# A change to a kernel

A Trainium2 kernel in Tile. Each change is traced through the code before it is run; then its result is given, and at the end why.

## The inputs

From the reference program:

~~~python
D_MODEL = 2048
BATCH = 1
SEQ = 256
DEPTH = 1
HEAD_DIM = 128
N_Q_HEADS = 8
N_KV_HEADS = 2
Q_GROUP = N_Q_HEADS // N_KV_HEADS
ATTN_W = N_Q_HEADS * HEAD_DIM
KV_W = N_KV_HEADS * HEAD_DIM
Q_BLOCK = 128
ROPE_AXIS_DIM = HEAD_DIM // 2
ROPE_THETA = 10000.0
GRID_W = 64
CONV_W = D_MODEL // 2
CONV_K = 3
OFF_Q = 0
OFF_K = OFF_Q + ATTN_W
OFF_V = OFF_K + KV_W
OFF_CH = OFF_V + KV_W
OFF_CB = OFF_CH + CONV_W
OFF_CC = OFF_CB + CONV_W
OFF_GA = OFF_CC + CONV_W
OFF_GC = OFF_GA + D_MODEL
W_IN = OFF_GC + D_MODEL
PEER_HEADS = 8
PEER_N_KEYS = 128
PEER_N_EXPERTS = PEER_N_KEYS * PEER_N_KEYS
PEER_DK = 256
PEER_HALF = PEER_DK // 2
PEER_TOPK = 16
PEER_CHUNK = 128
PLE_DIM = 256
EPS = 1e-6
N_HEADS = 16
HEAD_DIM_2 = D_MODEL // N_HEADS
N_KV_GROUPS = 4
GROUP_SIZE = N_HEADS // N_KV_GROUPS
Q_DIM = N_HEADS * HEAD_DIM_2
KV_DIM = N_KV_GROUPS * HEAD_DIM_2
CMP_LEN = 32
CMP_STRIDE = 16
SEL_BLOCK = 64
SEL_TOPN = 16
WINDOW = 512
Q_BLOCK_2 = 64
SSM_CH = D_MODEL
SSM_GROUP = 16
def setup_inputs(seed=0):
    out = dict(first_inputs(seed))
    for name, value in second_inputs(seed + 1).items():
        if name != "x":
            out[name + "_2"] = value
    return out
def setup_inputs(seed=0):
    import zlib
    import numpy as np
    out = dict(_drawn_inputs(seed))
    spreads = {}
    factors = {'g_q': 6.424,
     'g_k': 6.157,
     'g_ple': 6.447,
     'g_mix_2': 8.0,
     'pe_ck_2': 8.0,
     'pe_cv_2': 7.503,
     'a_re_2': 64.0,
     'a_im_2': 38.624,
     'log_dt_2': 49.064,
     'b_re_2': 55.752,
     'b_im_2': 53.944,
     'c_re_2': 54.504,
     'c_im_2': 56.408,
     'b_glu_2': 41.147,
     'g_mlp_2': 4.19,
     'g_final_2': 7.187}
    for name, (base, spread) in spreads.items():
        noise = np.random.default_rng([zlib.crc32(name.encode()), seed]).standard_normal(out[name].shape)
        drawn = base * np.exp(spread * noise) if base else spread * noise
        out[name] = __import__('jax').numpy.asarray(drawn.astype(out[name].dtype))
    for name, factor in factors.items():
        out[name] = (out[name] * factor).astype(out[name].dtype)
    return out
~~~

## The kernel

This version passes the check below. Parts that the changes do not touch are left out, as marked.

~~~python
import math
from collections import deque
from contextlib import ExitStack
import numpy as np
import concourse.bass as bass
import concourse.tile as tile
from concourse import mybir
F32 = mybir.dt.float32
# ... lines 9 to 14 stand in the diff
PSUM = bass.MemoryType.PSUM
DRAM = bass.MemoryType.DRAM
T = 256
D = 2048
KT = 16
EPS = 1e-6
JBS = [56, 40, 32]
NEG_BIG = -3.0e38
# ... lines 23 to 29 stand in the diff
def _blocks_f(w):
    k, m = w.shape
    return np.ascontiguousarray(w.reshape(k // 128, 128, m // 128, 128).transpose(2, 1, 0, 3)).reshape(m // 128, 128, k)
def _blocks_t(w, n=512):
    k, m = w.shape
# ... lines 35 to 37 left out
def layout(i):
# ... lines 39 to 48 left out
    ch, cb, cc = (_blocks_f(w[:, 1536 + 1024 * j:1536 + 1024 * (j + 1)]) for j in range(3))
    o["w_conv"] = np.stack([ch, cc, cb], axis=1).reshape(24, 128, 2048)
# ... lines 51 to 58 left out
    col = np.tile(np.arange(64), rows).astype(f)
    inv = (f(10000.0) ** (-np.arange(0, 64, 2, dtype=f) / f(64))).astype(f)
    ar, ac = row[:, None] * inv[None], col[:, None] * inv[None]
# ... lines 62 to 77 left out
    part = lambda c0, n: _blocks_f(w[:, c0:c0 + n])
# ... lines 79 to 110 left out
class K:
    def __init__(self, ctx, tc, I, out, dbg=None, NH=14):
        self.tc, self.nc, self.I, self.out, self.dbg = tc, tc.nc, I, out, dbg
        ep = lambda **k: ctx.enter_context(tc.tile_pool(**k))
        self.cst = ep(name="cst", bufs=1)
# ... lines 116 to 118 left out
        self.ps = ep(name="ps", bufs=1, space=PSUM)
        self.dr = ep(name="dr", bufs=1, space=DRAM)
        self.V = tc.nc.vector
        self.MM = tc.nc.tensor.matmul
        self.bg, self.lazy = deque(), deque()
        self.credit = 0.0
    def act(self, o, i, f=AF.Copy, **k):
        return self.nc.scalar.activation(o, i, f, **k)
    def h(self, shape, dt=F32, name="h"):
        return self.hp.tile(shape, dt, tag="H", name=name)
    LONG = ("rstd", "acc", "cond")
    NT = {"T0": 6, "T1": 4, "T2": 4, "A2": 2, "P2": 4, "S2": 2, "S1": 2, "pc": 2}
    OWN = {"uh": "A2", "p1": "P2", "p2": "P2", "hh": "P2", "ijT": "S2", "gT": "S1", "bp": "S2", "cp": "S1", "pc": "pc"}
    def t1(self, name, bufs=2, shape=(128, T), dt=F32):
        n = int(np.prod(shape[1:])) * 4
        if name in ("ca", "cb"):
            return self.tp.tile(list(shape), dt, tag=name, name=name, bufs=2 if name == "ca" else 3)
        if name in self.LONG:
            return self.tp.tile(list(shape), dt, tag=name, name=name, bufs=1)
        tag = self.OWN.get(name) or ("T0" if n <= 512 else "T1" if n <= 1024 else "T2")
        return self.tp.tile(list(shape), dt, tag=tag, name=name, bufs=self.NT[tag])
    def pst(self, name="ps"):
        return self.ps.tile([128, 2, T], F32, tag="ps", name=name, bufs=3)
    def pmt(self, name="pm"):
        return self.ps.tile([128, 512], F32, tag="pm", name=name, bufs=4)
    def dma(self, o, i):
        return self.nc.sync.dma_start(o, i)
    def task(self, cost, fn):
        self.bg.append((cost, fn))
    def later(self, cost, fn):
        self.lazy.append((cost, fn))
    def pop(self):
        cost, fn = (self.bg or self.lazy).popleft()
# ... lines 152 to 158 stand in the diff
        while self.bg or (both and self.lazy):
            self.pop()
        self.credit = max(self.credit, 0.0)
    def dma_w(self, o, i):
        return self.nc.sync.dma_start(o, i)
    def show(self, name, ap):
        if self.dbg and name in self.dbg:
            self.dma(self.dbg[name], ap)
    def const(self, name, shape=None, dt=F32):
        src = self.I[name]
        t = self.cst.tile(list(shape or src.shape), dt, name="c_" + name)
        self.dma(t, src)
        return t
    def x_out(self):
# ... lines 173 to 200 stand in the diff
        self.act(dst[:, 0], src)
        self.V.tensor_sub(dst[:, 1], src, dst[:, 0].bitcast(F32))
    def split_scaled(self, dst, src, scale):
        self.act(dst[:, 0], src, AF.Copy, scale=scale)
        self.V.scalar_tensor_tensor(dst[:, 1], src, scale, dst[:, 0].bitcast(F32), op0=OP.mult, op1=OP.subtract)
    def hl_alloc(self, nk, name="hl"):
        ts = []
        def get(k):
            while len(ts) <= k // 4:
                ts.append(self.h([128, 4, 2, T], F32R, name=name))
            return ts[k // 4][:, k % 4]
        return get
    def mm_f(self, ps, w, hl, nk, c0=0, k0=0, start=True, stop=True):
        for k in range(nk):
            hi, lo = w(c0 + k * 128, 128)
            x = hl(k0 + k)
            self.MM(ps, lhsT=hi, rhs=x, start=start and k == 0, stop=False, skip_group_check=True)
            self.MM(ps[:, 1], lhsT=lo, rhs=x[:, 0], start=False, stop=stop and k == nk - 1, skip_group_check=True)
    def gemm_f(self, src, hl, nk=KT):
# ... lines 220 to 225 stand in the diff
            self.act(a, ps[:, 0])
            if out is None:
# ... lines 228 to 245 stand in the diff
        for i, s in enumerate(srcs):
            self.nc.tensor.transpose(pm[:, i * 128:(i + 1) * 128], s, self.ident)
        self.act(dst, pm[:, :n * 128].rearrange("p (n t) -> p n t", n=n))
    def bcast_load(self, name, src_row, n, tile_=None):
        t = tile_ if tile_ is not None else self.cst.tile([128, n], F32, name=name)
        self.dma(t, bass.AP(tensor=src_row.tensor, offset=src_row.offset, ap=[[0, 128], [1, n]]))
        return t
    def setup(self):
        nc, V = self.nc, self.V
        self.x = [self.h([128, 8, T], F32, name="x") for _ in range(2)]
        self.xk = lambda k: self.x[k // 8][:, k % 8]
        self.ones = self.cst.tile([128, 128], F32, name="ones")
        V.memset(self.ones, 1.0)
        self.gcols = self.const("gcols")
# ... lines 260 to 280 stand in the diff
                kv = self.h([128, 2, 512], F32, "kv")
            pt = [self.pst("pt") for _ in range(2)]
            for kb in range(4):
                if c == 0:
                    xs = self.x[kb // 2][:, 4 * (kb % 2):4 * (kb % 2) + 4]
                    self.dma(xs, I["xT"][:, 4 * kb:4 * kb + 4])
                w = self.wload(I["w_qkv"][c * 4 + kb], pieces=2 if c == 0 else 1)
                for kk in range(4):
                    k = kb * 4 + kk
                    if c == 0:
# ... lines 291 to 300 stand in the diff
                act(rt, pm[:, :2])
            for tt in range(2):
                dst = kv[:, tt] if c == 2 else qz[:, tt, c * 512:(c + 1) * 512]
                act(dst, pt[tt].rearrange("p a b -> p (a b)"), AF.Copy, scale=rt[:, tt:tt + 1])
            if c == 0:
                self.dma(self.ada, I["b_ada"])
                hl = self.hl_alloc(KT, "hhl")
                for k in range(KT):
                    t = self.t1("cb", 3)
                    V.scalar_tensor_tensor(t, self.xk(k), self.g(0, k), rstd, op0=OP.mult, op1=OP.mult)
                    self.split(hl(k), t)
# ... lines 312 to 315 left out
                self.dma(rope, I["rope"])
# ... lines 317 to 325 left out
        ohl = self.hl_alloc(8, "ohl")
        rs = self.t1("rsh", 1, (128, 2, 10))
        def head_norm():
            ssq = self.t1("ssq", 1, (128, 2, 10))
            for tt in range(2):
# ... lines 331 to 337 stand in the diff
            z = src.rearrange("p (n d) -> p n d", n=n)
            V.tensor_mul(a, z, tab[:, tt, j][:, None, :].to_broadcast([128, n, 128]))
            for hf in range(2):
                for ax in range(2):
                    o = slice(ax * 64 + hf * 32, ax * 64 + hf * 32 + 32)
                    i = slice(ax * 64 + (1 - hf) * 32, ax * 64 + (1 - hf) * 32 + 32)
                    V.tensor_mul(b[:, :, o], z[:, :, i], tab[:, tt, j + 1, o][:, None, :].to_broadcast([128, n, 32]))
            V.tensor_add(a, a, b)
            V.tensor_mul(a, a, rs[:, tt, h0:h0 + n, None].to_broadcast([128, n, 128]))
# ... lines 347 to 351 left out
        def head(hd):
            g = hd // 4
            pm = self.pmt("psc").rearrange("p (a s) -> p a s", a=2)
            for qt in range(2):
                self.MM(pm[:, qt], lhsT=qT[:, hd, qt * 128:(qt + 1) * 128], rhs=kT[:, g], start=True, stop=True)
# ... lines 357 to 361 left out
            for qt in range(2):
                act(pr[:, qt], pm[:, qt], AF.Exp, bias=mx[:, qt:qt + 1], scale=sc, accum_out=sm[:, qt:qt + 1])
            V.reciprocal(sm, sm)
# ... lines 365 to 369 left out
            po = self.pmt("po")[:, :T]
            for sh in range(2):
                self.MM(po, lhsT=kv[:, sh, 256 + g * 128:256 + (g + 1) * 128], rhs=pT[:, sh], start=sh == 0, stop=sh == 1)
            self.split(ohl(hd), po)
        self.task(1.0, head_norm)
        for tt in range(2):
# ... lines 376 to 382 left out
        for m in range(8):
            a = self.comb(self.gemm_f(I["w_conv"][3 * m], hl))
            self.tick(2.0)
            b = self.comb(self.gemm_f(I["w_conv"][3 * m + 1], hl))
            self.tick(2.0)
# ... lines 388 to 392 left out
            act(c, up[:, 1:T + 1], AF.Copy, scale=convw[:, m, 1:2])
            V.scalar_tensor_tensor(c, up[:, 0:T], convw[:, m, 0:1], c, op0=OP.mult, op1=OP.add)
            V.scalar_tensor_tensor(c, up[:, 2:T + 2], convw[:, m, 2:3], c, op0=OP.mult, op1=OP.add)
            b = self.comb(self.gemm_f(I["w_conv"][3 * m + 2], hl))
            V.tensor_mul(c, c, b)
            self.split(chl(m), c)
            self.tick(1.0)
        mhl = self.hl_alloc(KT, "mhl")
        for m in range(KT):
            sg = []
            for j in range(2):
                s = self.comb(self.gemm_f(I["w_gate"][3 * m + j], hl))
                o = self.t1("sg", 3)
                act(o, s, AF.Sigmoid)
                sg.append(o)
                self.tick(1.2)
            w = self.wload(I["w_gate"][3 * m + 2])
            ys = []
            for j, src in enumerate((ohl, chl)):
                ps = self.pst()
                self.mm_f(ps, w, src, 8, c0=1024 * j)
                y = self.comb(ps)
                V.tensor_mul(sg[j], sg[j], y)
# ... lines 416 to 430 stand in the diff
        hi, lo = w(c0, n)
        for tt in range(2):
            o = pt[tt].rearrange("p a b -> p (a b)")[:, :n]
            s = slice(tt * 128, (tt + 1) * 128)
            self.MM(o, lhsT=x[:, 0, s], rhs=hi, start=start, stop=False, skip_group_check=True)
            self.MM(o, lhsT=x[:, 0, s], rhs=lo, start=False, stop=False, skip_group_check=True)
            self.MM(o, lhsT=x[:, 1, s], rhs=hi, start=False, stop=stop, skip_group_check=True)
# ... lines 438 to 445 stand in the diff
        self.dma(subk, I["subk"])
        sco = [self.h([128, 16, 128], F32, "sco") for _ in range(2)]
        pm = None
        for hp in range(16):
            o = self.comb(self.gemm_f(I["w_pq"][hp], qhl))
            q = self.t1("qp", 2)
            V.tensor_mul(q, o, rstd)
            if hp % 4 == 0:
                pm = [self.pmt("psc") for _ in range(2)]
            for tt in range(2):
                self.MM(pm[tt][:, hp % 4 * 128:(hp % 4 + 1) * 128], lhsT=q[:, tt * 128:(tt + 1) * 128], rhs=subk[:, hp], start=True, stop=True)
                if hp % 4 == 3:
                    act(sco[tt][:, hp - 3:hp + 1], pm[tt].rearrange("p (n d) -> p n d", n=4))
            t = self.t1("xg", 2)
            V.scalar_tensor_tensor(t, self.xk(hp), self.g(1, hp), rstd, op0=OP.mult, op1=OP.mult)
            self.split(uhl(hp), t)
            self.tick(1.0 if hp < 12 else 0.0)
        for tt in range(2):
# ... lines 464 to 467 left out
        for b, nb in enumerate(JBS):
            gel = []
            for j in range(nb):
                if j % 8 == 0:
                    gel.append(self.h([128, 8, T], F32, "gel"))
                o = self.comb(self.gemm_f(I["peer_u"][j0 + j], uhl))
                act(gel[j // 8][:, j % 8], o, AF.Gelu)
                self.tick(U_TICK[b > 0])
            if b == 0:
                self.flush()
                ya = [self.h([128, D], F32, "ya") for _ in range(2)]
            last = b == len(JBS) - 1
            for dh in range(2):
                pm = lambda: self.pmt("pv").rearrange("p (a b) -> p a b", a=2)
                pt = [self.pst("pv")] + [pm() if dh else self.pst("pv") for _ in range(2)] + [pm()]
                pt = [pt[:2], pt[2:]]
                for j in range(nb):
                    g = gel[j // 8][:, j % 8]
                    if dh == 0:
                        if j % 8 == 0:
                            gt = self.h([128, 16, 8, 16], F32, "gt")
                            self.dma(gt.rearrange("p c j t -> p c (j t)"),
# ... lines 490 to 493 left out
                    if j % 2 == 0:
                        w = self.wload(I["peer_v"][:, j0 + j:j0 + j + 2, dh * 1024:(dh + 1) * 1024],
                                       view=lambda d: d.rearrange("p (j c) -> p j c", j=2))
                    for tt in range(2):
                        s = slice(tt * 128, (tt + 1) * 128)
                        for part, ws in ((0, (0, 1)), (1, (0,))):
                            for wi in ws:
                                for dc in range(2):
                                    o = pt[tt][dc].rearrange("p a b -> p (a b)")
                                    self.MM(o, lhsT=hh[:, part, s], rhs=w(j % 2 * 1024 + dc * 512, 512)[wi],
                                            start=j == 0 and part == 0 and wi == 0,
                                            stop=j == nb - 1 and part == 1, skip_group_check=True)
                    self.tick(V_TICK[dh])
                    if last and dh and j == 12:
                        self.ple_load(0)
                with self.tc.high_priority(2 * PRI):
                    for tt in range(2):
                        for dc in range(2):
                            dst = ya[tt][:, dh * 1024 + dc * 512:dh * 1024 + (dc + 1) * 512]
                            src = pt[tt][dc].rearrange("p a b -> p (a b)")
                            if b == 0:
                                act(dst, src)
                            else:
# ... lines 517 to 524 stand in the diff
                    if dh:
                        self.flush()
                        self.ple_proj()
            if b == 0:
                self.queue_params()
            j0 += nb
        for i in range(2):
            self.show(f"x2_{i}", self.x[i])
    def x2_tile(self, m, ya):
        pm = self.pmt("px")
        for tt in range(2):
# ... lines 536 to 542 stand in the diff
        ij = self.t1("ijT", 1, (128, 2, T))
        ijg = [ij[:, 0], ij[:, 1], self.t1("gT")]
        self.gd = self.dr.tile([16, 128, 2048], F32, name="gd")
        B = [{}, {}]
        def alloc(tt):
# ... lines 548 to 550 left out
        def level1(tt, hp):
            sv, si = B[tt]["sv"], B[tt]["si"]
            src = sco[tt][:, hp]
            s2 = self.t1("s2", 2, (128, 128))
            V.max(sv[:, hp, 0:8], src)
            V.max_index(si[:, hp, 0:8], sv[:, hp, 0:8], src)
            V.match_replace(s2, sv[:, hp, 0:8], src, NEG_BIG)
            V.max(sv[:, hp, 8:16], s2)
            V.max_index(si[:, hp, 8:16], sv[:, hp, 8:16], s2)
        def cands(tt):
# ... lines 561 to 563 left out
            V.tensor_tensor(b["cand"], sv[:, 0::2, :, None].to_broadcast([128, 8, 16, 16]),
                            sv[:, 1::2, None, :].to_broadcast([128, 8, 16, 16]), op=OP.add)
            b["tv"] = self.t1("tv", 1, (128, 8, 16))
            b["tp"] = self.t1("tpo", 1, (128, 8, 16), U32)
        def level2(tt, hd):
            b = B[tt]
            tv, tp = b["tv"], b["tp"]
            src = b["cand"][:, hd].rearrange("p a b -> p (a b)")
            s2 = self.t1("s3", 2)
            V.max(tv[:, hd, 0:8], src)
            V.max_index(tp[:, hd, 0:8], tv[:, hd, 0:8], src)
            V.match_replace(s2, tv[:, hd, 0:8], src, NEG_BIG)
            V.max(tv[:, hd, 8:16], s2)
            V.max_index(tp[:, hd, 8:16], tv[:, hd, 8:16], s2)
        def softmax(tt):
# ... lines 579 to 581 left out
            V.tensor_tensor(tv, tv, mx[:, :, None].to_broadcast([128, 8, 16]), op=OP.subtract)
            act(tv, tv, AF.Exp)
            V.tensor_reduce(mx, tv, axis=AX.X, op=OP.add)
# ... lines 585 to 610 left out
        gs = {}
# ... lines 612 to 643 left out
    def queue_ada(self, j0, j1, fin):
        V, I, act = self.V, self.I, self.act
        box = {}
# ... lines 647 to 650 left out
        def gemv(kq, j):
# ... lines 652 to 654 left out
            for e in range(4):
                v = w[:, e * 512:(e + 1) * 512]
                V.scalar_tensor_tensor(v, v, 1.0, box["c"], op0=OP.mult, op1=OP.mult, accum_out=s[:, e:e + 1])
            V.tensor_add(self.ada[:, 4 * j:4 * j + 4], self.ada[:, 4 * j:4 * j + 4], s)
        def scale(e):
            s = self.ada[:, 48 * e + 16:48 * e + 32]
            V.scalar_tensor_tensor(self.gs[:, e], s, 1.0, self.gcols[:, 3 + e], op0=OP.add, op1=OP.mult)
        for kq in range(4):
            self.later(0.1, lambda kq=kq: start(kq))
            for j in range(j0, j1):
                self.later(2.5, lambda kq=kq, j=j: gemv(kq, j))
        if fin is not None:
            self.later(0.3, lambda: scale(fin))
    def ple_load(self, half):
        V, I, act = self.V, self.I, self.act
        if half == 0:
            pT = self.t1("pT", 2, (128, 2, T))
            self.dma(pT, I["pT"])
            self.php = [self.t1("php", 1, (128, 2, T), F32R) for _ in range(2)]
            for k in range(2):
                self.split(self.php[k], pT[:, k])
            self.plp = []
        wp = self.h([128, 8, 2, 128], F32, "wp")
        self.dma(wp.rearrange("p a b c -> p (a b c)"), I["w_ple"][half])
        self.wq = [self.h([128, 8, 2, 128], F32R, "wq") for _ in range(2)]
        act(self.wq[0], wp)
        V.tensor_sub(self.wq[1], wp, self.wq[0].bitcast(F32))
    def ple_proj(self):
        self.plp.append(self.h([128, 8, T], F32, "plp"))
        for m in range(0, 8, 2):
            pm = self.pst("pp")
            for e in range(2):
                for k in range(2):
                    wh, wl = (w[:, m + e, k] for w in self.wq)
                    x = self.php[k]
                    for n, (w, xx) in enumerate(((wl, x[:, 0]), (wh, x[:, 1]), (wh, x[:, 0]))):
                        self.MM(pm[:, e], lhsT=w, rhs=xx, start=k == 0 and n == 0, stop=k == 1 and n == 2, skip_group_check=True)
            self.act(self.plp[-1][:, m:m + 2], pm)
# ... lines 693 to 713 stand in the diff
    def queue_params(self):
        nc, V, I, act = self.nc, self.V, self.I, self.act
        self.s5m = self.cst.tile([128, 64], F32, name="s5m")
        self.s5k = self.cst.tile([128, 2, 64], F32, name="s5k")
        self.ed = self.dr.tile([KT, 128, 4, 512], F32, name="ed")
        box = {}
        def start():
            t = self.h([128, 2, 16, 64], F32, "pw")
            box["pw"] = t[:, 0].rearrange("p (c l) n -> p c l n", c=2)
            self.scr = lambda n: t[:, 1, 8 * (n[0] == "g") + int(n[1])]
        def params():
            prm = self.t1("prm", 1, (128, 3, 64))
            self.dma(prm, I["s5p"])
            pw = box["pw"]
# ... lines 728 to 742 left out
            V.reciprocal(den, den)
            V.tensor_scalar(lr, lr, -1.0, None, op0=OP.add)
# ... lines 745 to 747 left out
            V.tensor_mul(self.s5k[:, 0], a, den)
# ... lines 749 to 751 left out
            V.tensor_mul(self.s5k[:, 1], a, den)
        def powers():
            pw = box["pw"]
# ... lines 755 to 762 left out
        def table(p0):
            S = {}
            def low():
# ... lines 766 to 770 left out
                for l in range(6):
                    n = 1 << l
                    for c in range(2):
                        V.tensor_tensor(uv[:, c, :, :, :n], e[:, :, :, :n],
                                        box["pw"][:, c, l, p0:p0 + 2, None, None].to_broadcast([128, 2, 2, n]), op=OP.mult)
                    V.tensor_sub(e[:, :, 0, n:2 * n], uv[:, 0, :, 0, :n], uv[:, 1, :, 1, :n])
                    V.tensor_add(e[:, :, 1, n:2 * n], uv[:, 0, :, 1, :n], uv[:, 1, :, 0, :n])
            def scale(l):
                n = 1 << l
                for q in range(2):
                    act(S["uv"][:, 0, q, :, :n], S["e"][:, q, :, :n], AF.Copy, scale=box["pw"][:, 1, l, p0 + q:p0 + q + 1])
            def add(l):
                n = 1 << l
                e, uv = S["e"], S["uv"]
                for q in range(2):
                    pr = box["pw"][:, 0, l, p0 + q:p0 + q + 1]
                    for c, op in ((0, OP.subtract), (1, OP.add)):
                        V.scalar_tensor_tensor(e[:, q, c, n:2 * n], e[:, q, c, :n], pr, uv[:, 0, q, 1 - c, :n], op0=OP.mult, op1=op)
                if l == 7:
                    self.dma(self.ed[p0 // 4, :, p0 % 4:p0 % 4 + 2], S["t"][:, 0].rearrange("p (q x) -> p q x", q=2))
            return low, scale, add
        self.later(0.1, start)
        self.later(8.0, params)
# ... lines 794 to 809 stand in the diff
        for p0 in range(0, 66, 2):
            if prev:
                self.later(0.6, lambda t=prev: (t[2](6), t[1](7)))
            cur = table(p0) if p0 < 64 else None
            if cur:
                self.later(1.9, lambda t=cur: (t[0](), t[1](6)))
            if prev:
                self.later(0.9, lambda t=prev: t[2](7))
            prev = cur
    def s5_exp(self, out, x):
        V = self.V
# ... lines 821 to 824 left out
        V.tensor_scalar(n, c, 1.4426950408889634, magic, op0=OP.mult, op1=OP.add)
        V.tensor_scalar(n, n, magic, None, op0=OP.subtract)
        V.scalar_tensor_tensor(r, n, -0.693359375, c, op0=OP.mult, op1=OP.add)
        V.scalar_tensor_tensor(r, n, 2.12194440054690583e-4, r, op0=OP.mult, op1=OP.add)
        co = [1.0 / math.factorial(k) for k in range(9)]
        V.tensor_scalar(p, r, co[8], co[7], op0=OP.mult, op1=OP.add)
        for k in range(6, -1, -1):
            V.tensor_mul(p, p, r)
            V.tensor_scalar(p, p, co[k], None, op0=OP.add)
        V.tensor_scalar(n1, n, 0.5, magic, op0=OP.mult, op1=OP.add)
        V.tensor_scalar(n1, n1, magic, None, op0=OP.subtract)
        V.tensor_sub(n, n, n1)
        for e in (n1, n):
            i = t("e5").bitcast(mybir.dt.int32)
            V.tensor_scalar(e, e, 127.0, 8388608.0, op0=OP.add, op1=OP.mult)
# ... lines 840 to 842 left out
    def s5_sincos(self, so, co, th):
        V = self.V
# ... lines 845 to 847 left out
        V.tensor_scalar(k, th, 2.0 / math.pi, magic, op0=OP.mult, op1=OP.add)
        V.tensor_scalar(k, k, magic, None, op0=OP.subtract)
        rest, first = math.pi / 2, True
        for bits in (8, 8, 8, 8, 24):
# ... lines 852 to 854 left out
            V.scalar_tensor_tensor(r, k, -piece, th if first else r, op0=OP.mult, op1=OP.add)
            first = False
        V.tensor_mul(z, r, r)
        V.tensor_scalar(s, z, 2.7557319e-6, -1.9841270e-4, op0=OP.mult, op1=OP.add)
        for cf in (8.3333333e-3, -1.6666667e-1):
            V.tensor_mul(s, s, z)
            V.tensor_scalar(s, s, cf, None, op0=OP.add)
# ... lines 862 to 864 left out
        V.tensor_scalar(c, z, -2.7557319e-7, 2.4801587e-5, op0=OP.mult, op1=OP.add)
        for cf in (-1.3888889e-3, 4.1666667e-2, -0.5):
            V.tensor_mul(c, c, z)
            V.tensor_scalar(c, c, cf, None, op0=OP.add)
        V.tensor_mul(c, c, z)
        V.tensor_scalar(c, c, 1.0, None, op0=OP.add)
        V.tensor_scalar(q, k, 0.25, -0.375, op0=OP.mult, op1=OP.add)
        V.tensor_scalar(q, q, magic, None, op0=OP.add)
        V.tensor_scalar(q, q, magic, None, op0=OP.subtract)
        V.scalar_tensor_tensor(q, q, -4.0, k, op0=OP.mult, op1=OP.add)
        V.tensor_scalar(od, q, 1.0, None, op0=OP.is_equal)
        V.tensor_scalar(w, q, 3.0, None, op0=OP.is_equal)
        V.tensor_add(od, od, w)
        ev = k
        V.tensor_scalar(ev, od, -1.0, 1.0, op0=OP.mult, op1=OP.add)
# ... lines 880 to 886 left out
        V.tensor_scalar(w, w, 1.0, None, op0=OP.add)
        V.tensor_mul(so, r, w)
        V.tensor_scalar(w, q, 1.0, None, op0=OP.is_equal)
        V.tensor_scalar(z, q, 2.0, None, op0=OP.is_equal)
        V.tensor_add(w, w, z)
        V.tensor_scalar(w, w, -2.0, 1.0, op0=OP.mult, op1=OP.add)
# ... lines 893 to 906 stand in the diff
    def s5_stages(self, kt, u, ys):
        nc, V, I, act = self.nc, self.V, self.I, self.act
        uh = self.t1("uh", 2, (128, 2, T), F32R)
        self.split(uh, u)
        act(ys(kt), u, AF.Copy, scale=self.g(7, kt))
        et = self.h([128, 4, 2, T], F32, "et2")
        self.dma(et.rearrange("p q c t -> p q (c t)"), self.ed[kt])
        b = self.t1("b", 2, (128, 2, 128))
        self.dma(b, I["s5b"][kt])
        m = self.t1("bp", 2, (128, 2, 2, 128), F32R)
        bp = [m[:, j] for j in range(2)]
        cp = self.t1("cp", 2, (128, 4, 2, 32))
        self.dma(cp.rearrange("p q r n -> p (q r n)"), self.cd[kt])
# ... lines 920 to 922 left out
        def inputs(q):
            rows = slice(32 * q, 32 * q + 32)
            pb = S[q] = self.pmt("pb").rearrange("p (c t) -> p c t", c=2)
            for r in range(2):
                for n, (i, j) in enumerate(((0, 0), (0, 1), (1, 0))):
                    self.MM(pb[:, r], lhsT=bp[i][rows, r], rhs=uh[rows, j], start=n == 0, stop=n == 2)
        def scan(q):
            pb, e, g = S[q], et[:, q], 4 * kt + q
            er, ei = (e[:, j:j + 1, :].to_broadcast([128, 2, T]) for j in range(2))
# ... lines 932 to 937 left out
            for r in range(2):
                V.tensor_tensor_scan(p1[:, r], self.s5m[:, g:g + 1].to_broadcast([128, T]), p1[:, r], 0.0, op0=OP.mult, op1=OP.add)
# ... lines 940 to 944 left out
        def outputs(q):
            if q == 0:
                S["py"] = self.ps.tile([128, T], F32, tag="py", name="py", bufs=1)
# ... lines 948 to 951 left out
                V.tensor_add(y, y, S["py"])
                act(y, y, AF.Gelu_apprx_tanh)
        return inputs, scan, outputs
    def compress(self, kcv):
        nc, V, I, act = self.nc, self.V, self.I, self.act
# ... lines 957 to 959 left out
        def stage(e, lh):
# ... lines 961 to 970 left out
            for l in range(16):
                o = 16 * lh
                bl = self.t1("bl", 4, (128, 4, 15))
                src = kcv[:, 4 * e:4 * e + 4, o + l:o + l + 225:16]
# ... lines 975 to 991 left out
        V, act = self.V, self.act
# ... lines 993 to 995 left out
        pm = self.pmt("psc")
# ... lines 997 to 1006 left out
        V.tensor_reduce(mx, v, axis=AX.X, op=OP.max)
        V.tensor_tensor(v, v, bc(mx), op=OP.subtract)
        act(v, v, AF.Exp)
        V.tensor_tensor(v, v, self.cmask[:, 1, :, None, :].to_broadcast([128, 2, 4, 15]), op=OP.mult)
        V.tensor_reduce(mx, v, axis=AX.X, op=OP.add)
# ... lines 1012 to 1014 left out
        V.tensor_tensor(v, v, bc(mx), op=OP.mult)
        return pc
    def nsa_stages(self, qh, ksw, vsw, vc, pc, gn):
        nc, V, act = self.nc, self.V, self.act
# ... lines 1019 to 1021 left out
        def scores(hd, br):
            q, kt = qh(hd), ksw[:, 4 * br + hd // 4]
# ... lines 1024 to 1064 left out
    def block2_mix(self):
        nc, V, I, act = self.nc, self.V, self.I, self.act
        hl = self.norm_mod(0, "u1")
# ... lines 1068 to 1071 left out
        ys = lambda m: yt[m // 8][:, m % 8]
        kcv = self.h([128, 8, T], F32, "kcv")
# ... lines 1074 to 1094 left out
        def gates():
            ps = self.pst()
# ... lines 1097 to 1116 left out
        def gb(m):
            def go():
                if m % 8 == 0:
                    sgb.append(self.h([128, 8, T], F32, "sgb"))
                o = self.comb(self.gemm_f(I["w2_gb"][m], hl))
                act(sgb[m // 8][:, m % 8], o, AF.Sigmoid)
            return go
        work = [fm(I["w2_kcv"], m, kcv[:, m]) for m in range(8)]
# ... lines 1125 to 1134 left out
        for i, w in enumerate(work):
            if n < KT and len(blocks) >= U_STEP * n:
                blocks.append(("u", n))
                n += 1
            pos.append(len(blocks))
            blocks.append(("w", w))
        at = [[] for _ in range(len(blocks) + 1)]
        def put(t, fn):
            at[min(int(t), len(blocks))].append((t, fn))
        box = {}
        kc, vc, cst = self.compress(kcv)
        for j, fn in enumerate(cst):
# ... lines 1147 to 1151 left out
        for j, (h, br) in enumerate(steps):
# ... lines 1153 to 1156 left out
            put(t + 1, lambda h=h, br=br: pr(h, br))
            put(t + 2, lambda h=h, br=br: va(h, br))
            t += NSA_STEP
        st5 = {}
        for p in range(64):
# ... lines 1162 to 1176 stand in the diff
        yhl = self.hl_alloc(KT, "yhl")
        for k in range(KT):
            self.split(yhl(k), ys(k))
        mhl = self.hl_alloc(KT, "m2")
        for m in range(KT):
            y = ys(m)
            V.tensor_mul(y, y, sgb[m // 8][:, m % 8])
            o = self.comb(self.gemm_f(I["w_glu"][m], yhl))
            act(o, o, AF.Sigmoid, bias=self.g(6, m))
# ... lines 1186 to 1216 stand in the diff
                for e in range(2):
                    self.mm_f(ps, self.wload(I["w_down"][m, 2 * half + e]), rl, KT, k0=16 * e, start=e == 0, stop=e == 1)
# ... lines 1219 to 1232 stand in the diff
        self.peer()
        self.ple()
        self.block2_mix()
        self.mlp()
def build(tc, I, out, dbg=None):
    with ExitStack() as ctx:
        K(ctx, tc, I, out, dbg).run()
def kernel(**inputs):
# ... lines 1241 to 1244 left out
    aps = {n: nc.dram_tensor("in_" + n, v.shape, mybir.dt.from_np(v.dtype), kind="ExternalInput").ap()
# ... lines 1246 to 1251 left out
    return np.ascontiguousarray(y.transpose(2, 1, 0)).reshape(1, T, D)
~~~

## The check

Each version is built for the chip and then run in the instruction-level simulator with its race detector on. The run must end, and the outputs must be finite and agree with the reference within bounds. A version can fail by a data race, a semaphore race, a deadlock, NaN or inf, wrong values, a read of memory that it has not written, or a refusal by the build. The simulator fills memory that was never written with NaN and refuses most reads of bytes that still belong to an earlier tile. Tile gives a tile its slot at its first write; tiles of one tag take their slots in the order in which the code first writes them, while other ready work may be reordered; a deadlock over slots is found when the kernel is built. The race detector takes semaphore waits and drains, with what follows from them, as order. Queue order serves between TensorE's matmuls and transposes, except in the row-tile case below; on another engine it does not order a compute instruction's write after an earlier compute instruction's read, whatever the distance. It also counts as data races, when nothing orders them, two engines on one PSUM bank and 32-partition quadrant, reads included; two matmuls from different row tiles of one tiling mode into one bank and quadrant; and two Pool instructions in which different Q7 cores both read or both write the same 16 partitions, the cores being counted from each operand's start partition. A wait on an engine's compute instruction covers its earlier compute instructions. Most reads of SBUF or PSUM bytes last written under another tensor's name are refused, padding included.

## Change 1, to the kernel above

~~~diff
--- before.py
+++ after.py
@@ -9,6 +9,7 @@
 F32R = mybir.dt.float32r
 BF16 = mybir.dt.bfloat16
 U32 = mybir.dt.uint32
+I32 = mybir.dt.int32
 AF = mybir.ActivationFunctionType
 OP = mybir.AluOpType
 AX = mybir.AxisListType
@@ -23,7 +24,8 @@
 PRI = 5000
 U_STEP = 5.1
 NSA_STEP = 1.4
-GLU_TICK = 1.6
+GLU_TICK = 1.4
+MLP_TICK = 1.5
 LAZY_TICK = 1.7
 U_TICK = (3.3, 1.2)
 V_TICK = (0.4, 0.6)
@@ -152,7 +154,10 @@
         self.credit -= cost
         fn()
     def tick(self, us):
-        self.credit = min(self.credit + (us if self.bg else min(us, LAZY_TICK)), 8.0)
+        if self.bg:
+            self.credit = min(self.credit + us, 8.0)
+        elif self.lazy:
+            self.credit = min(self.credit + min(us, LAZY_TICK), max(2.6, self.lazy[0][0]))
         while (self.bg or self.lazy) and self.credit >= 0.5 * (self.bg or self.lazy)[0][0]:
             self.pop()
     def flush(self, both=False):
@@ -173,28 +178,32 @@
         self.xd = self.dr.tile([128, KT, T], F32, name="xd")
         for i in range(2):
             self.dma(self.xd[:, 8 * i:8 * i + 8], self.x[i])
-    def x_in(self):
-        self.x = [self.h([128, 8, T], F32, name="x") for _ in range(2)]
-        for i in range(2):
-            self.dma(self.x[i], self.xd[:, 8 * i:8 * i + 8])
-    def wload(self, src, cols=2048, view=None, pieces=1):
+    def x_in(self, i):
+        self.x = (self.x if i else []) + [self.h([128, 8, T], F32, name="x")]
+        self.dma(self.x[i], self.xd[:, 8 * i:8 * i + 8])
+    def wload(self, src, cols=2048, view=None, pieces=1, later=False):
         w = self.st.tile([128, 2048], F32, tag="w", name="w", bufs=3)
         dst = w[:, :cols]
         for i in range(pieces):
             n = cols // pieces
             self.dma_w(view(dst) if view else dst[:, i * n:(i + 1) * n], src if pieces == 1 else src[:, i * n:(i + 1) * n])
-        parts = []
-        for c in range(0, cols, 1024):
+        parts = {}
+        def part(e):
+            c = 1024 * e
             n = min(1024, cols - c)
             wh = self.st.tile([128, 1024], F32R, tag="wh", name="wh", bufs=3)
             wl = self.st.tile([128, 1024], F32R, tag="wl", name="wl", bufs=3)
             with self.tc.high_priority(PRI):
                 self.act(wh[:, :n], w[:, c:c + n])
                 self.V.tensor_sub(wl[:, :n], w[:, c:c + n], wh[:, :n].bitcast(F32))
-            parts.append((wh, wl))
+            parts[e] = wh, wl
+        for e in range(0 if later else -(-cols // 1024)):
+            part(e)
         def get(c0, n):
-            h, l = parts[c0 // 1024]
-            c = c0 % 1024
+            e, c = c0 // 1024, c0 % 1024
+            if e not in parts:
+                part(e)
+            h, l = parts[e]
             return h[:, c:c + n], l[:, c:c + n]
         return get
     def split(self, dst, src):
@@ -220,6 +229,13 @@
         ps = self.pst()
         self.mm_f(ps, self.wload(src), hl, nk)
         return ps
+    def gemm_group(self, srcs, hl):
+        pss = [self.pst() for _ in srcs]
+        ws = [self.wload(src, later=True) for src in srcs]
+        for e in range(2):
+            for ps, w in zip(pss, ws):
+                self.mm_f(ps, w, hl, 8, c0=1024 * e, k0=8 * e, start=e == 0, stop=e == 1)
+        return pss
     def comb(self, ps, out=None):
         with self.tc.high_priority(2 * PRI):
             a = self.t1("ca")
@@ -228,18 +244,6 @@
                 out = self.t1("cb", 3)
             self.V.tensor_add(out, ps[:, 1], a)
         return out
-    def rsqrt(self, out, src, scale, shape):
-        ms = self.t1("rq0", 1, shape)
-        r = self.t1("rq1", 1, shape)
-        t = self.t1("rq2", 1, shape)
-        V = self.V
-        V.tensor_scalar(ms, src, scale, EPS, op0=OP.mult, op1=OP.add)
-        self.act(t, ms, AF.Sqrt)
-        V.reciprocal(r, t)
-        V.tensor_mul(t, r, r)
-        V.tensor_mul(t, t, ms)
-        V.tensor_scalar(t, t, -0.5, 1.5, op0=OP.mult, op1=OP.add)
-        V.tensor_mul(out, r, t)
     def transpose4(self, dst, srcs):
         pm = self.pmt("pt")
         n = len(srcs)
@@ -260,21 +264,52 @@
         self.g = lambda n, k: self.gcols[:, n, k:k + 1]
         self.ada = self.cst.tile([128, 96], F32, name="ada")
         self.gs = self.cst.tile([128, 2, KT], F32, name="gs2")
-    def sumsq(self, acc, k, first):
-        sq = acc if first else self.t1("sq", 2)
+    def sumsq(self, k):
+        if k == 0:
+            self.acc = [self.t1("acc")]
+        sq = self.acc[0] if k == 0 else self.t1("sq", 2)
         self.act(sq, self.xk(k), AF.Square)
-        if not first:
-            self.V.tensor_add(acc, acc, sq)
-    def rstd_from(self, acc, out):
-        pm = self.pmt("pss")
-        self.MM(pm[:, :T], lhsT=self.ones, rhs=acc, start=True, stop=True)
-        self.rsqrt(out, pm[:, :T], 1.0 / D, (128, T))
+        if k == KT - 1:
+            self.acc.append(sq)
+        elif k:
+            self.V.tensor_add(self.acc[0], self.acc[0], sq)
+    def inv_sqrt(self, ms, out):
+        V = self.V
+        shape = list(ms.shape)
+        r, h, t = (self.t1(n, 1, shape) for n in ("rq1", "rq2", "rq3"))
+        V.tensor_scalar(r.bitcast(I32), ms.bitcast(I32), -0.5, 1597463007.0, op0=OP.mult, op1=OP.add)
+        V.tensor_mul(h, ms, r)
+        V.tensor_mul(h, h, r)
+        V.tensor_scalar(t, h, 0.375, -1.25, op0=OP.mult, op1=OP.add)
+        V.tensor_mul(t, t, h)
+        V.scalar_tensor_tensor(r, t, 1.875, r, op0=OP.add, op1=OP.mult)
+        V.tensor_mul(h, ms, r)
+        V.tensor_mul(h, h, r)
+        V.scalar_tensor_tensor(out, h, -3.0, r, op0=OP.add, op1=OP.mult)
+    def rstd_row(self):
+        V = self.V
+        with self.tc.high_priority(2 * PRI):
+            pm = self.pmt("pss")
+            for n, a in enumerate(self.acc):
+                for tt in range(2):
+                    self.MM(pm[:, 2 * n + tt:2 * n + tt + 1], lhsT=a[:, tt * 128:(tt + 1) * 128], rhs=self.ones[:, :1], start=True, stop=True)
+            ms, col = self.t1("rq0", 1, (128, 2)), self.t1("rt", 1, (128, 2))
+            V.tensor_scalar(ms, pm[:, :2], 1.0 / D, EPS, op0=OP.mult, op1=OP.add)
+            V.scalar_tensor_tensor(ms, pm[:, 2:4], 1.0 / D, ms, op0=OP.mult, op1=OP.add)
+            self.inv_sqrt(ms, col)
+            pm = self.pmt("pss")[:, :T]
+            for tt in range(2):
+                self.MM(pm[:, tt * 128:(tt + 1) * 128], lhsT=col[:, tt:tt + 1].to_broadcast([128, 128]), rhs=self.ident, start=True, stop=True)
+            rstd = self.t1("rstd", 1)
+            self.act(rstd, pm, AF.Copy, scale=-0.5)
+        return rstd
+    def scaled(self, m, g):
+        if m % 8 == 0:
+            self.xg = (self.xg if m else []) + [self.h([128, 8, T], F32, "xg")]
+        self.act(self.xg[m // 8][:, m % 8], self.xk(m), AF.Copy, scale=g)
     def mixer(self):
         nc, V, I, act = self.nc, self.V, self.I, self.act
         xhl = self.hl_alloc(KT, "xhl")
-        acc = self.t1("acc", 1)
-        rstd = self.t1("rstd", 1)
-        rt = self.cst.tile([128, 2], F32, name="rt")
         qz = self.h([128, 2, 1024], F32, "qz")
         for c in range(3):
             if c == 2:
@@ -291,10 +326,11 @@
                         self.split_scaled(xhl(k), self.xk(k), self.g(0, k))
                     self.mm_t(pt, w, kk * 512, 512, xhl(k), k == 0, k == KT - 1)
                     if c == 0:
-                        self.sumsq(acc, k, k == 0)
+                        self.sumsq(k)
             if c == 0:
                 self.ident = self.const("ident")
-                self.rstd_from(acc, rstd)
+                rstd = self.rstd_row()
+                rt = self.cst.tile([128, 2], F32, name="rt")
                 pm = self.pmt("prt")
                 for tt in range(2):
                     self.MM(pm[:, tt:tt + 1], lhsT=rstd[0:1, tt * 128:(tt + 1) * 128], rhs=self.ones[0:1, 0:1], start=True, stop=True)
@@ -331,7 +367,9 @@
                 for hd in range(10):
                     src = qz[:, tt, hd * 128:(hd + 1) * 128] if hd < 8 else kv[:, tt, (hd - 8) * 128:(hd - 7) * 128]
                     act(self.t1("junk", 2, (128, 128)), src, AF.Square, accum_out=ssq[:, tt, hd:hd + 1])
-            self.rsqrt(rs, ssq, 1.0 / 128, (128, 2, 10))
+            V.tensor_scalar(ssq, ssq, 1.0 / 128, EPS, op0=OP.mult, op1=OP.add)
+            self.inv_sqrt(ssq, rs)
+            V.tensor_scalar(rs, rs, -0.5, None, op0=OP.mult)
         def rotate(tt, src, n, j, h0):
             ab = self.h([128, 2, n, 128], F32, "rab")
             a, b = ab[:, 0], ab[:, 1]
@@ -416,15 +454,13 @@
             V.tensor_add(sg[0], sg[0], sg[1])
             self.split(mhl(m), sg[0])
             self.tick(0.8)
-        acc = self.t1("acc", 1)
         qhl = self.qhl = self.hl_alloc(KT, "qhl")
         for m in range(KT):
             o = self.comb(self.gemm_f(I["w_out1"][m], mhl))
             V.tensor_add(self.xk(m), self.xk(m), o)
-            self.sumsq(acc, m, m == 0)
+            self.sumsq(m)
             self.split_scaled(qhl(m), self.xk(m), self.g(1, m))
             self.tick(1.2 if m < 12 else 0.0)
-        self.acc = acc
         for i in range(2):
             self.show(f"x1_{i}", self.x[i])
     def mm_t(self, pt, w, c0, n, x, start, stop):
@@ -438,8 +474,7 @@
     def peer(self):
         nc, V, I, act = self.nc, self.V, self.I, self.act
         qhl = self.qhl
-        rstd = self.t1("rstd", 1)
-        self.rstd_from(self.acc, rstd)
+        rstd = self.rstd_row()
         uhl = self.hl_alloc(KT, "uhl")
         self.x_out()
         subk = self.h([128, 16, 128], F32, "subk")
@@ -517,8 +552,8 @@
                                 V.tensor_add(dst, dst, src)
                 if last:
                     if dh == 0:
-                        self.x_in()
-                        self.acc = self.t1("acc", 1)
+                        self.x_in(0)
+                        self.x_in(1)
                         self.xhl = self.hl_alloc(KT, "xhl")
                     for m in range(8 * dh, 8 * dh + 8):
                         self.task(1.5, lambda m=m: self.x2_tile(m, ya))
@@ -536,7 +571,7 @@
             self.nc.tensor.transpose(pm[:, tt * 128:(tt + 1) * 128], ya[tt][:, m * 128:(m + 1) * 128], self.ident)
         self.V.tensor_add(self.xk(m), self.xk(m), pm[:, :T])
         self.split_scaled(self.xhl(m), self.xk(m), self.g(2, m))
-        self.sumsq(self.acc, m, m == 0)
+        self.sumsq(m)
     def queue_choice(self, sco):
         nc, V, I, act = self.nc, self.V, self.I, self.act
         iota = self.const("iota")
@@ -693,21 +728,20 @@
     def ple(self):
         nc, V, I, act = self.nc, self.V, self.I, self.act
         xhl = self.xhl
-        rstd = self.t1("rstd", 1)
-        self.rstd_from(self.acc, rstd)
-        acc = self.t1("acc", 1)
+        first = self.gemm_group([I["w_pg"][m] for m in range(2)], xhl)
+        rstd = self.rstd_row()
+        self.ple_load(1)
         for m in range(KT):
-            if m == 1:
-                self.ple_load(1)
+            if m == 5:
                 self.ple_proj()
-            o = self.comb(self.gemm_f(I["w_pg"][m], xhl))
+            o = self.comb(first[m] if m < 2 else self.gemm_f(I["w_pg"][m], xhl))
             V.tensor_mul(o, o, rstd)
             act(o, o, AF.Sigmoid)
             V.tensor_mul(o, o, self.plp[m // 8][:, m % 8])
             V.tensor_add(self.xk(m), self.xk(m), o)
-            self.sumsq(acc, m, m == 0)
+            self.sumsq(m)
+            self.scaled(m, self.gs[:, 0, m:m + 1])
             self.tick(1.0)
-        self.acc = acc
         self.flush(True)
         for i in range(2):
             self.show(f"x3_{i}", self.x[i])
@@ -794,16 +828,19 @@
         self.later(4.0, powers)
         self.cd = self.dr.tile([KT, 128, 256], F32, name="cd")
         def outputs(kt):
-            c = self.t1("c", 2, (128, 4, 2, 32))
-            self.dma(c, I["s5c"][kt])
-            cp = self.t1("cpw", 2, (128, 4, 2, 32))
-            ct = self.t1("ct", 2, (128, 4, 2, 32))
-            kk = [self.s5k[:, j, 4 * kt:4 * kt + 4, None, None].to_broadcast([128, 4, 2, 32]) for j in range(2)]
-            V.tensor_tensor(cp, c, kk[0], op=OP.mult)
-            V.tensor_tensor(ct, c, kk[1], op=OP.mult)
-            V.tensor_sub(cp[:, :, 0], cp[:, :, 0], ct[:, :, 1])
-            V.scalar_tensor_tensor(cp[:, :, 1], cp[:, :, 1], -1.0, ct[:, :, 0], op0=OP.mult, op1=OP.subtract)
-            self.dma(self.cd[kt], cp.rearrange("p q r n -> p (q r n)"))
+            c = box["c"]
+            if kt < KT - 1:
+                load(kt + 1)
+            t = self.t1("cpw", 2, (128, 2, 4, 2, 32))
+            for j in range(2):
+                V.tensor_tensor(t[:, j], c, self.s5k[:, j, 4 * kt:4 * kt + 4, None, None].to_broadcast([128, 4, 2, 32]), op=OP.mult)
+            V.tensor_sub(t[:, 0, :, 0], t[:, 0, :, 0], t[:, 1, :, 1])
+            V.scalar_tensor_tensor(t[:, 0, :, 1], t[:, 0, :, 1], -1.0, t[:, 1, :, 0], op0=OP.mult, op1=OP.subtract)
+            self.dma(self.cd[kt], t[:, 0].rearrange("p q r n -> p (q r n)"))
+        def load(kt):
+            box["c"] = self.t1("c", 2, (128, 4, 2, 32))
+            self.dma(box["c"], I["s5c"][kt])
+        self.later(0.0, lambda: load(0))
         for kt in range(KT):
             self.later(1.2, lambda kt=kt: outputs(kt))
         prev = None
@@ -893,14 +930,16 @@
         V.tensor_mul(co, s, w)
     def norm_mod(self, e, name):
         V = self.V
-        rstd = self.t1("rstd", 1)
-        self.rstd_from(self.acc, rstd)
+        rstd = self.rstd_row()
         hl = self.hl_alloc(KT, name)
         for k in range(KT):
-            t = self.t1("cb", 3)
-            V.scalar_tensor_tensor(t, self.xk(k), self.gs[:, e, k:k + 1], rstd, op0=OP.mult, op1=OP.mult)
+            xg = self.xg[k // 8]
+            n = {0: 2, 2: 2}.get(k, 4 if k % 4 == 0 else 0)
+            if n:
+                xn = xg[:, k % 8:k % 8 + n]
+                V.tensor_tensor(xn, xn, rstd[:, None, :].to_broadcast([128, n, T]), op=OP.mult)
+            t, x = xg[:, k % 8], hl(k)
             sh = self.ada[:, 48 * e + k:48 * e + k + 1]
-            x = hl(k)
             self.act(x[:, 0], t, AF.Identity, bias=sh)
             V.scalar_tensor_tensor(x[:, 1], t, sh, x[:, 0].bitcast(F32), op0=OP.add, op1=OP.subtract)
         return hl
@@ -1162,15 +1201,19 @@
             t = 1 + U_STEP * p / 4
             for e in range(3):
                 put(t + e, lambda p=p, e=e: st5[p // 4][e](p % 4))
+        first = self.gemm_group([I["w2_u"][0], I["w2_kcv"][0]], hl)
         for i, (kind, w) in enumerate(blocks):
             if kind == "u":
-                st5[w] = self.s5_stages(w, self.comb(self.gemm_f(I["w2_u"][w], hl)), ys)
+                st5[w] = self.s5_stages(w, self.comb(self.gemm_f(I["w2_u"][w], hl) if w else first[0]), ys)
+            elif i < 2:
+                self.comb(first[i], kcv[:, i - 1])
             else:
                 w()
             for _, fn in sorted(at[i], key=lambda a: a[0]):
                 fn()
         for _, fn in sorted(at[-1], key=lambda a: a[0]):
             fn()
+        self.credit = 0.0
         self.queue_ada(16, 20, 1)
         for i in range(2):
             self.show(f"ya_{i}", qs[i])
@@ -1186,31 +1229,31 @@
             V.tensor_mul(o, o, y)
             V.tensor_add(o, o, qh(m))
             self.split(mhl(m), o)
+            if m in (7, 11):
+                self.x_in(m // 4 - 1)
             self.tick(GLU_TICK)
-        self.x_in()
-        acc = self.t1("acc", 1)
         for m in range(KT):
             o = self.comb(self.gemm_f(I["w_out2"][m], mhl))
             V.scalar_tensor_tensor(self.xk(m), o, self.ada[:, 32 + m:33 + m], self.xk(m), op0=OP.mult, op1=OP.add)
-            self.sumsq(acc, m, m == 0)
+            self.sumsq(m)
+            self.scaled(m, self.gs[:, 1, m:m + 1])
             self.tick(GLU_TICK if m < 12 else 0.0)
         self.flush(True)
         self.queue_ada(20, 24, None)
-        self.acc = acc
         for i in range(2):
             self.show(f"h1_{i}", self.x[i])
     def mlp(self):
         nc, V, I, act = self.nc, self.V, self.I, self.act
         hl = self.norm_mod(1, "u2")
-        acc = self.t1("acc", 1)
+        first = self.gemm_group([I["w_up"][m] for m in range(2)], hl)
         for half in range(2):
             rl = self.hl_alloc(32, "rl")
             for m in range(32):
-                o = self.comb(self.gemm_f(I["w_up"][32 * half + m], hl))
+                o = self.comb(first[m] if half == 0 and m < 2 else self.gemm_f(I["w_up"][32 * half + m], hl))
                 act(o, o, AF.Relu)
                 act(o, o, AF.Square)
                 self.split(rl(m), o)
-                self.tick(1.4)
+                self.tick(MLP_TICK if half or m > 2 else 0.0)
             self.flush(True)
             for m in range(KT):
                 ps = self.pst()
@@ -1219,14 +1262,13 @@
                 o = self.comb(ps)
                 V.scalar_tensor_tensor(self.xk(m), o, self.ada[:, 80 + m:81 + m], self.xk(m), op0=OP.mult, op1=OP.add)
                 if half:
-                    self.sumsq(acc, m, m == 0)
-        rstd = self.t1("rstd", 1)
-        self.rstd_from(acc, rstd)
-        for k in range(0, KT, 4):
-            o = self.h([128, 4, T], F32, "o")
-            for e in range(4):
-                V.scalar_tensor_tensor(o[:, e], self.xk(k + e), self.g(5, k + e), rstd, op0=OP.mult, op1=OP.mult)
-            self.dma(self.out[:, k:k + 4], o)
+                    self.sumsq(m)
+                    act(self.xk(m), self.xk(m), AF.Copy, scale=self.g(5, m))
+        rstd = self.rstd_row()
+        for k, n in ((0, 2), (2, 2), (4, 4), (8, 4), (12, 4)):
+            x = self.x[k // 8][:, k % 8:k % 8 + n]
+            V.tensor_tensor(x, x, rstd[:, None, :].to_broadcast([128, n, T]), op=OP.mult)
+            self.dma(self.out[:, k:k + n], x)
     def run(self):
         self.setup()
         self.mixer()
~~~

### Trace

1. The hunks in order.
 - Constants: I32, GLU_TICK 1.6 to 1.4, new MLP_TICK 1.5.
 - `tick`: the credit cap becomes `max(2.6, self.lazy[0][0])` when only lazy tasks remain.
 - `x_in(i)` loads one half of x. `wload` can split its "wh"/"wl" parts on demand.
 - `gemm_group`: two "ps" tiles and two "w" tiles open together.
 - `rsqrt` is replaced by `inv_sqrt`; `sumsq` keeps its last square in a "sq" tile; `rstd_from` becomes `rstd_row`.
 - `scaled` writes "xg" tiles (tag H) with scale `g`.
 - `mixer`, `head_norm`, `peer`, `x2_tile` use the new helpers.
 - `ple` uses `gemm_group` and calls `scaled` with `self.gs[:, 0, m:m + 1]`.
 - `queue_params`: `load` prefetches "c"; "cpw" becomes 2048 bytes.
 - `norm_mod` multiplies "xg" by rstd in place and no longer reads `self.gs`.
 - `block2_mix`: the first two products come from a group, credit is reset, `x_in` goes inside the GLU loop, and the w_out2 loop calls `scaled` with `self.gs[:, 1, m:m + 1]`.
 - `mlp`: group for w_up, tail computed in place on x.

2. `inv_sqrt` numbers. The seed is `-0.5 * bits + 1597463007`, computed in fp32. Bits near 2^30 round to multiples of 64 or so, which is about 1e-5 relative, far below the seed's own 3.4% error. The next lines form r(1.875 - 1.25h + 0.375h²), a third-order step leaving about 1e-4. The last forms (h - 3)r, which is -2 times the Newton result. `rstd_row` multiplies by -0.5 in its Copy, and `head_norm` by -0.5 on `rs`. Signs and factors agree.

3. `rstd_row` shapes. Two accumulators times two halves give columns 0..3 of a "pm" bank. With lhsT `a[:, 128 cols]` and rhs `ones[:, :1]`, each output is [128,1]. The four columns are closed groups, each written once with start=True; the Trainium skill's PSUM page says clearing touches the written-bits and not the data, so the earlier columns survive. `ms` takes one PSUM tensor per Vector instruction, which is legal. The second product has lhsT equal to `col` broadcast over 128 columns and rhs the identity, so every row holds col transposed. `ident` is loaded before the first call.

4. T0 slots. `rq0`, `rt`, `rq1`, `rq2`, `rq3` make five live of six. In `head_norm`, ssq, rs and the three temporaries make five while "junk" tiles are already dead. That closes.

5. Does the retained "sq" block tag T1? It has four slots. sq for k = 15 stays until `rstd_row`. In `ple` the lazy flush lies between; even with `outputs` holding two "c" tiles there, three of four would be in use. "cpw" at 2048 bytes moves to T2. No cycle shows in the printed lines.

6. `gemm_group`. Two "w" tiles of three and two "ps" of three. Parts are made in the order w0 e0, w1 e0, w0 e1, w1 e1, each consumed before a fourth "wh" is wanted, so three slots serve. The accumulation stays open in two different PSUM tiles, hence in different banks. In `block2_mix`, `blocks[0]` is ("u", 0), since n = 0 satisfies `len(blocks) >= 0`; `blocks[1]` is the w2_kcv m = 0 entry, because 1 >= 5.1 is false. `first[1]` goes to `kcv[:, 0]`, as required.

7. Who writes `self.gs` before `scaled` reads it? The tile comes from `self.gs = self.cst.tile([128, 2, KT], F32, name="gs2")`, and setup ends there with no memset. The printed writer is `scale(e)`, which writes `self.gs[:, e]` and is queued only by `queue_ada` with `fin` set. For e = 0 the queueing call is in left-out lines, so that use stays undecided.

8. For e = 1, the call is `self.queue_ada(16, 20, 1)`, issued in `block2_mix` after all blocks. Columns j = 16..19 fill ada[64:80], which is exactly what `scale(1)` reads (48 + 16 = 64). The queue then holds 4 starts at 0.1, 16 gemv at 2.5 and one scale at 0.3: 0.4 + 40 + 0.3 = 40.7 of cost, with `scale(1)` at the very end, popped from the left in order.

9. What pops before w_out2's first trip? `self.credit = 0.0` stands just before the queueing. The GLU loop calls `self.tick(GLU_TICK)` 16 times, adding min(1.4, 1.7) = 1.4 each while lazy is non-empty. The total is 22.4. A pop needs half the cost in hand, so spending can exceed credit by at most 1.25: about 23.7 of 40.7. First trip: credit 1.4 pops the start (0.1), leaving 1.3, then gemv j = 16 (1.3 >= 1.25), leaving -1.2. The second trip reaches 0.2 and pops nothing. After 16 trips some nine gemv have run, in kq = 2 of 0..3. Neither kq = 3 nor `scale(1)` has been issued. If older lazy entries remained, `scale(1)` would come later still.

10. Does a flush lie between? The lines from the yhl loop to the w_out2 loop show no flush. `self.flush(True)` stands after the w_out2 loop. Before the change the reader was `norm_mod(1, ...)`, after that flush. Now `self.scaled(m, self.gs[:, 1, m:m + 1])` runs at m = 0 of w_out2, ahead of any tick there. Even with all 12 further ticks (16.8) the total is 39.2, so `scale(1)` comes at about the twelfth trip at the earliest.

11. Could the scheduler put the write first? Tile tracks dependencies in program order: the read at m = 0 is traced before `scale(1)` writes, so the later write waits for the read. The read takes `gs[:, 1, 0]`, bytes in a single-buffer constant tile whose e = 1 half no earlier printed line writes. This is met on every schedule.

12. Remaining places. `x_in(1)` at m = 11 precedes w_out2's use of x. `norm_mod` multiplies in pieces 2, 2, 4, 4, 4, starting at k = 0, 2, 4, 8, 12, and none crosses an "xg" tile. The `mlp` tail scales x after `sumsq`, with matching pieces.

13. Weighing. The arithmetic and slot counts hold where visible. The certain fault is the moved read of `gs[:, 1]`, ahead of its only writer in the lazy queue. The memory was never written and holds NaN. The forecast is a failure by a read of unwritten memory.

Verdict before the run: it reads memory that it has not written, or goes out of bounds (chance of passing: 5 in 100).

### Result

The version read memory that it had not written, or went out of bounds.

~~~text
RuntimeError: Attempt to read data for sbuf tensor gs2_79 (id: 11) accessed memory that's uninitialized
~~~

## Trying a fix

Steps 7 to 10 found this: `gs2_79` in the message is the tile named "gs2", and its half e = 1 is read by the w_out2 loop before `scale(1)` leaves the lazy queue. The message names no half. Step 7 left e = 0 undecided in `ple`, where the same read also precedes `self.flush(True)`.

~~~diff
--- before.py
+++ after.py
@@ -741,7 +741,8 @@
             V.tensor_add(self.xk(m), self.xk(m), o)
             self.sumsq(m)
-            self.scaled(m, self.gs[:, 0, m:m + 1])
             self.tick(1.0)
         self.flush(True)
+        for m in range(KT):
+            self.scaled(m, self.gs[:, 0, m:m + 1])
         for i in range(2):
             self.show(f"x3_{i}", self.x[i])
@@ -1237,7 +1238,8 @@
             V.scalar_tensor_tensor(self.xk(m), o, self.ada[:, 32 + m:33 + m], self.xk(m), op0=OP.mult, op1=OP.add)
             self.sumsq(m)
-            self.scaled(m, self.gs[:, 1, m:m + 1])
             self.tick(GLU_TICK if m < 12 else 0.0)
         self.flush(True)
+        for m in range(KT):
+            self.scaled(m, self.gs[:, 1, m:m + 1])
         self.queue_ada(20, 24, None)
         for i in range(2):
~~~

`self.flush(True)` empties both queues, so `scale(0)` and `scale(1)` are traced before any `scaled` call reads their half, and x is already final there. The two "xg" tiles now open later; with two of x and four of `hl` they make eight of 14 H slots, so no slot deadlock is expected. What remains is a second fault that the first hid, such as one in the T tags or in the new `rstd_row` arithmetic. Chance of passing: 82 in 100.

The patched version passed the check.

The pass confirms that calling `scaled` after `self.flush(True)` cures the unwritten read; it was not run on a chip. The patch keeps "xg" and its in-place product, but no longer issues the `scaled` calls inside the product loops. The e = 0 hunk is a precaution that no run tested alone. The `queue_ada` call for `scale(0)` is not printed, but the kernel before the change passed the check with `norm_mod(0, ...)` reading that half straight after the flush in `ple`, so the writer has been traced by the end of that flush.

## Why change 1 failed

The deciding rule is that bytes must be written earlier in program order than their read, since Tile takes its dependencies from that order. The kernel before the change read `gs` at the printed places only in `norm_mod`, after `self.flush(True)` had run the deferred writer. On a chip (not run) the scales of the MLP's input would be leftover SBUF bytes, so its results would be wrong.

The trace in hindsight. The forecast of the trace was right, and for the real cause; steps 8 to 10 decided it. Step 10 sets its bound too early in "`scale(1)` comes at about the twelfth trip at the earliest": `scale(1)` needs 40.4 + 0.15 = 40.55 of credit and all 28 ticks give 39.2, so ticks never pop it; only the later `self.flush(True)` does. This strengthens the finding. Step 7 left the e = 0 half open on left-out lines, and it stays open: the patched version moves that use too. The block order in step 6 also rested on left-out lines after `work = [...]`; the patched version keeps it and passes. Step 6's reason for `blocks[1]`, "because 1 >= 5.1 is false", is wrong though its conclusion holds: the test is an `if` made once per work item, so the first work item is appended right after ("u", 0) with no second test.

To carry over. When a read is moved ahead of a flush that drains a deferred queue, add up the queued cost before its writer and the credit the ticks give by then, and check that the writer has been traced before the first read.
